# A change to a kernel

A Trainium2 kernel in raw Bass. Each change is traced through the code before it is run; then its result is given, and at the end why.

## The inputs

From the reference program:

~~~python
D_MODEL = 1024
BATCH = 1
SEQ = 1024
DEPTH = 1
DEC_BATCH = 1
DEC_SEQ = 256
PAST_LEN = 128
GRID_W = 64
WIN_H = 8
WIN_W = 16
NA_HEADS = 8
NA_HEAD_DIM = 64
D_NA = NA_HEADS * NA_HEAD_DIM
RWKV_HEADS = 8
RWKV_HEAD_DIM = 64
D_RWKV = RWKV_HEADS * RWKV_HEAD_DIM
DECAY_LORA = 64
ICLR_LORA = 64
GATE_LORA = 128
N_DIR = 2
D_FF = 4 * D_MODEL
N_BRANCH = 2
D_SHIFT = 3 * D_RWKV + N_DIR * DECAY_LORA + N_DIR * ICLR_LORA + GATE_LORA
D_IN = 3 * D_NA + D_SHIFT + N_BRANCH * D_MODEL
RMS_EPS = 1e-6
GN_EPS = 64e-5
kernel_name = 'hybrid_natten_rwkv7_encoder'
_drawn_inputs = setup_inputs
def setup_inputs(seed: int = 0) -> dict:
    key = jax.random.key(seed)
    ks = jax.random.split(key, 32)
    f32 = jnp.float32
    def nrm(k, shape, scale):
        return jax.random.normal(k, shape, f32) * scale
    return {
        'x_prompt': nrm(ks[0], (BATCH, SEQ, D_MODEL), 1.0),
        'x_sample': nrm(ks[1], (DEC_BATCH, DEC_SEQ, D_MODEL), 1.0),
        'w_in': nrm(ks[2], (DEPTH, D_MODEL, D_IN), D_MODEL ** -0.5),
        'b_gate': nrm(ks[3], (DEPTH, N_BRANCH * D_MODEL), 0.1),
        'rpb': nrm(ks[4], (DEPTH, NA_HEADS, 2 * WIN_H - 1, 2 * WIN_W - 1), 0.1),
        'mu_prev': jax.random.uniform(ks[5], (DEPTH, D_SHIFT), f32, 0.0, 0.5),
        'mu_next': jax.random.uniform(ks[6], (DEPTH, D_SHIFT), f32, 0.0, 0.5),
        'w0': jax.random.uniform(ks[7], (DEPTH, N_DIR, D_RWKV), f32, -6.0, -0.5),
        'w2': nrm(ks[8], (DEPTH, N_DIR, DECAY_LORA, D_RWKV), 0.1),
        'a0': nrm(ks[9], (DEPTH, N_DIR, D_RWKV), 0.1),
        'a2': nrm(ks[10], (DEPTH, N_DIR, ICLR_LORA, D_RWKV), 0.1),
        'g2': nrm(ks[11], (DEPTH, GATE_LORA, D_RWKV), GATE_LORA ** -0.5),
        'k_k': 0.85 + nrm(ks[12], (DEPTH, D_RWKV), 0.02),
        'k_a': 1.0 + nrm(ks[13], (DEPTH, D_RWKV), 0.02),
        'r_k': nrm(ks[14], (DEPTH, RWKV_HEADS, RWKV_HEAD_DIM), 0.1),
        'ln_w': 1.0 + nrm(ks[15], (DEPTH, D_RWKV), 0.02),
        'ln_b': nrm(ks[16], (DEPTH, D_RWKV), 0.02),
        'w_proj_a': nrm(ks[17], (DEPTH, D_NA, D_MODEL), D_NA ** -0.5),
        'w_proj_b': nrm(ks[18], (DEPTH, D_RWKV, D_MODEL), D_RWKV ** -0.5),
        'w_out': nrm(ks[19], (DEPTH, D_MODEL, D_MODEL), D_MODEL ** -0.5),
        'w_up': nrm(ks[20], (DEPTH, D_MODEL, D_FF), D_MODEL ** -0.5),
        'w_down': nrm(ks[21], (DEPTH, D_FF, D_MODEL), D_FF ** -0.5),
        'norm_pre_mix': 1.0 + nrm(ks[22], (DEPTH, D_MODEL), 0.02),
        'norm_post_mix': 1.0 + nrm(ks[23], (DEPTH, D_MODEL), 0.02),
        'norm_pre_ffn': 1.0 + nrm(ks[24], (DEPTH, D_MODEL), 0.02),
        'norm_post_ffn': 1.0 + nrm(ks[25], (DEPTH, D_MODEL), 0.02),
    }
def setup_inputs(seed=0):
    import zlib
    import numpy as np
    out = dict(_drawn_inputs(seed))
    spreads = {}
    factors = {'k_k': 10.674,
     'k_a': 3.349,
     'ln_w': 11.079,
     'ln_b': 12.224,
     'norm_post_mix': 10.631,
     'norm_pre_ffn': 39.087,
     'norm_post_ffn': 58.468,
     'rpb': 6.24}
    for name, (base, spread) in spreads.items():
        noise = np.random.default_rng([zlib.crc32(name.encode()), seed]).standard_normal(out[name].shape)
        drawn = base * np.exp(spread * noise) if base else spread * noise
        out[name] = __import__('jax').numpy.asarray(drawn.astype(out[name].dtype))
    for name, factor in factors.items():
        out[name] = (out[name] * factor).astype(out[name].dtype)
    return out
~~~

## The kernel

This version passes the check below. Parts that the changes do not touch are left out, as marked.

~~~python
import concourse.bass as bass
from concourse import mybir
from contextlib import ExitStack
import math
F32, F32R = mybir.dt.float32, mybir.dt.float32r
ACT = mybir.ActivationFunctionType
ALU = mybir.AluOpType
AX = mybir.AxisListType
P = 128
D = 1024
KD = D // P
TP, TS = 1024, 256
T = TP + TS
NT = T // P
GROUPS = ((0, 512), (512, 512), (1024, 256))
NG = len(GROUPS)
GRID_W = 64
WIN_H, WIN_W = 8, 16
HD = 64
CT = 4
D_SH = 1920
E_SH = D_SH // P
# ... lines 23 to 26 left out
NC = T // C
NC_P = TP // C
BT = 256
NB = T // BT
NB_P = TP // BT
GR = BT // C
STEPS = CT * NB
# ... lines 34 to 39 stand in the diff
NEG = -1e30
PM_MUP, PM_MUN, PM_BG, PM_G1, PM_G2 = 0, 15, 30, 46, 54
PM_RK = 62
NPC = 9
PM_EPS = PM_RK + CT * NPC
PM_ZERO = PM_EPS + 3
PM_N = PM_ZERO + 1
(W0A, W0B, A0A, A0B, K_K, K_A, R_K, LN_W, LN_B, K_1A) = range(10)
CN_ID, CN_ONES, CN_MEAN = 0, 128, 256
CN_HEADS, CN_ROWS = 384, 416
CN_N = 544
# ... lines 51 to 59 left out
def split_tiles(ctx, nc, name, shape):
    return [ctx.enter_context(nc.sbuf_tensor(f"{name}{part}", shape, mybir.dt.float32r))[
        tuple(slice(None) for _ in shape)] for part in ("h", "l")]
class Steps:
    def __init__(self, eng, sem, base=0):
        self.eng, self.sem, self.base, self.n = eng, sem, base, 0
# ... lines 66 to 70 left out
def products(nc, out, stationary, moving, first, last):
    pairs = ((0, 0), (0, 1), (1, 0))
    for n, (a, b) in enumerate(pairs):
        mm = nc.tensor.matmul(out, stationary[a], moving[b], start=first and n == 0,
                              stop=last and n == len(pairs) - 1)
    return mm
def zero_like(ap, zero):
    for _ in range(len(ap.shape) - 2):
        zero = zero.unsqueeze(1)
    return zero.to_broadcast(list(ap.shape))
def placed(nc, name, offset, shape, kind=F32):
    return nc.alloc_sbuf_tensor_at(name, shape, kind, offset=offset)[tuple(slice(None) for _ in shape)]
def carve(nc, regions):
    left = [list(r) for r in regions]
    def place(name, shape):
        size = -(-4 * math.prod(shape[1:]) // 32) * 32
        spot = next(r for r in left if r[1] - r[0] >= size)
# ... lines 88 to 94 stand in the diff
        def sem(n):
            sems.append(nc.alloc_semaphore("sc_" + n))
            return sems[-1]
# ... lines 98 to 101 left out
        joins = cs[:, CS_L:CS_L + LEVELS * 2 * C].rearrange("p (l t) -> p l t", l=LEVELS)
# ... lines 103 to 106 left out
        placed = slice(0, 32 * NG)
# ... lines 108 to 116 left out
        lw, cum, neg, icl, fac = (sb(f"sc_{n}", [P, 2, BT]) for n in ("lw", "cum", "neg", "icl", "fac"))
        by_chunk = lambda ap: ap.rearrange("p (n t) -> p n t", t=C)
        kk = [sb(f"sc_kk{n}", [P, T]) for n in range(2)]
        kds = [sb(f"sc_kds{n}", [P, T]) for n in range(2)]
        y = [sb(f"sc_y{n}", [P, T]) for n in range(2)]
        sq, bv = (sb(f"sc_{n}", [P, T]) for n in ("sq", "bv"))
# ... lines 123 to 125 left out
        XYS = [sb(f"sc_xy{h}", [P, HALF, 2, 2, C]) for h in range(2)]
        XY = [XYS[g // HALF][:, g % HALF, :, :, :] for g in range(GR)]
        AI, Q1, PT, UT = ([sb(f"sc_{n}{g}", [P, 2, C]) for g in range(GR)]
                          for n in ("ai", "q", "pt", "ut"))
        S = [sb(f"sc_s{n}", [P, 2, C]) for n in range(2)]
        kept = sb("sc_kept", [P, 2, C])
        ps = ctx.enter_context(nc.psum_tensor("sc_ps", [P, 8, 512], F32))
        units = lambda b, lo, n: ps[:, b, lo:lo + 2 * n].rearrange("p (u t) -> p u t", u=2)
        two_banks = lambda b: ps[:, b:b + 2, :].rearrange("p b t -> p (b t)")
        apart = lambda b, at: ps[:, b:b + 2, at:at + C]
        side_by_side = lambda b, at: two_banks(b)[:, at:at + 2 * C].rearrange("p (u t) -> p u t", u=2)
        Y_AT, X_AT = 0, 1
        level_bank = [g % HALF * 2 for g in range(GR)]
# ... lines 139 to 143 left out
        flips_out = ps[:, GRAM_BANK, 0:HALF * C].rearrange("p (g t) -> p g t", g=HALF)
        flip_out = [ps[:, GRAM_BANK, g % HALF * C:(g % HALF + 1) * C] for g in range(GR)]
# ... lines 146 to 152 left out
        neg_ready, exps_ready, prep_own, arr_ready, icl_used = (
# ... lines 154 to 157 left out
        first_ready, x1_ready, q_ps, q_ready, xy_ps, xy_ready = (
            sem("first"), sem("x1"), sem("q_ps"), sem("q"), sem("xy_ps"), sem("xy"))
        kept_ready, flip_ps, flipped = sem("kept"), sem("flip_ps"), sem("flipped")
        p_ps, p_ready, u_ps, u_ready, s_ps, s_ready, y_ps, y_ready = (
            sem("p_ps"), sem("p"), sem("u_ps"), sem("u"), sem("s_ps"), sem("s"), sem("y_ps"), sem("y"))
        sqk_ready, ss_ps, nrm_ready, rn_ready, rnb_ps, kk_ready = (
            sem("sqk"), sem("ss_ps"), sem("nrm"), sem("rn"), sem("rnb_ps"), sem("kk"))
        mean_ps, yc_ready, sqy_ready, var_ps, std_ready, rs_ready, rsb_ps, yn_ready = (
            sem("mean_ps"), sem("yc"), sem("sqy"), sem("var_ps"), sem("std"), sem("rs"),
            sem("rsb_ps"), sem("yn"))
# ... lines 168 to 174 stand in the diff
        across = lambda rows, u: other[rows.start] if u else rows
        col = lambda ct, n: params[:, PM_RK + ct * NPC + n:PM_RK + ct * NPC + n + 1]
        def chunk(u, g):
# ... lines 178 to 205 left out
        def nth(q, l, g):
            return ((q * 2 + g // HALF) * LEVELS + l) * HALF + g % HALF + 1
        def side_step(t):
            return divmod(t // 2 - 1 if t % 2 == 0 else t // 2, NB)
# ... lines 210 to 212 left out
        def _(sp):
            for ct in range(CT):
                sp.dma_start(wl[:, ct, :, :], lora[ct, :, :, :]).then_inc(lora_in[ct], 16)
                if ct == 0:
# ... lines 217 to 222 stand in the diff
            def prepare(q):
                ct, i = divmod(q, NB)
                a, r, b, k = (AR[q % 2][:, n, :, :] for n in range(4))
                raw_r, raw_k = sT[:, ct, :], sT[:, ct + CT, :]
                pool.wait_ge(icl_ready, q + 1)
                pool.wait_ge(cum_ready, 2 * q + 2)
                own.mark(nc.gpsimd.tensor_scalar(fac[:, :, :], icl[:, :, :], col(ct, K_A), k1a[:, ct:ct + 1],
# ... lines 230 to 234 left out
                own.wait()
                nc.gpsimd.tensor_tensor(k, fac[:, :, :], both_blocks(raw_k, i), ALU.mult).then_inc(icl_used, 1)
# ... lines 237 to 250 left out
                own.wait()
# ... lines 252 to 267 left out
                nc.gpsimd.tensor_tensor(r, both_blocks(raw_r, i), cum[:, :, :], ALU.mult).then_inc(arr_ready, 1)
            def prepare_first():
# ... lines 270 to 273 left out
                own.wait()
                own.mark(nc.gpsimd.tensor_tensor(k, fac[:, :, :], both_blocks(sT[:, CT, :], 0), ALU.mult))
                own.wait()
# ... lines 277 to 279 left out
                own.wait()
# ... lines 281 to 283 left out
                nc.gpsimd.tensor_copy(edge[0][:, :, 1], cum[:, 1, BT - C::-C]).then_inc(arr_ready, 1)
            def bonus_in(ct):
                pool.wait_ge(arr_ready, (ct + 1) * NB)
                nc.gpsimd.tensor_tensor(kds[ct % 2][:, :], sT[:, ct, :], kds[ct % 2][:, :], ALU.mult
                                        ).then_inc(rkk_ready, 1)
            def plus_bonus(ct):
                yt = y[ct % 2]
                pool.wait_ge(yn_ready, (ct + 1) * NG)
                pool.wait_ge(bv_ready, (ct + 1) * NG)
# ... lines 293 to 295 left out
            for q in range(STEPS):
                ct, i = divmod(q, NB)
                if q + 1 < STEPS:
# ... lines 299 to 305 left out
            bonus_in(CT - 1)
            for ct in range(CT - 1):
# ... lines 308 to 314 stand in the diff
                                        ).then_inc(wb_split, 1)
            c = CT - 1
            for p in range(NG):
# ... lines 318 to 324 stand in the diff
            def lora_products(q):
                ct, i = divmod(q, NB)
# ... lines 327 to 336 left out
            def gram_products(q, g):
                n = q * GR + g
                pe.wait_ge(arr_ready, q + 1)
# ... lines 340 to 375 left out
            def level_q(q, l, g):
                n = q * GR + g
                if l == 0:
                    pe.wait_ge(x1_ready, n + 1)
                    if n >= HALF:
                        pe.wait_ge(xy_ready, nth(q, 0, g) - HALF)
                else:
                    pe.wait_ge(xy_ready, nth(q, l - 1, g))
# ... lines 384 to 388 left out
            def level_xy(q, l, g):
                pe.wait_ge(q_ready, nth(q, l, g))
# ... lines 391 to 402 left out
                last.then_inc(xy_ps, 1)
            def state_in(q, g):
                i, n = q % NB, q * GR + g
                pe.wait_ge(tok_ready, n + 1)
                pe.wait_ge(xy_ready, nth(q, LEVELS - 1, g))
# ... lines 408 to 421 left out
            def solved(q, g):
# ... lines 423 to 429 left out
                last.then_inc(u_ps, 1)
# ... lines 431 to 622 left out
            pe.wait_ge(y_ready, STEPS * GR)
            pe.wait_ge(s_ready, STEPS * GR)
# ... lines 625 to 634 left out
            for n in range(2):
                pe.wait_ge(rs_ready, c * PARTS + (n + 1) * PARTS // 2)
                part = slice(n * 256, (n + 1) * 256)
                for p in range(NG):
                    at, w = part.start - in_piece(p).start, GROUPS[p][1]
                    if at >= 0:
                        last = nc.tensor.matmul(ps[:, p, at:at + 256], by_row[place(p), :], norms[1][place(p), part],
                                                start=True, stop=True)
                        if n:
# ... lines 644 to 649 stand in the diff
                ct = q // NB
                if n == 0:
                    act.wait_ge(z_ps, q + 1)
                    if q:
                        act.wait_ge(cum_ready, 2 * q)
                elif q == 1:
                    act.wait_ge(arr_ready, 1)
# ... lines 657 to 677 left out
            def k_norm(ct, bank):
                act.wait_ge(ss_ps, ct + 1)
                nc.scalar.activation(norms[0][placed, :], ps[placed, bank, :], ACT.Sqrt,
                                     bias=params[placed, PM_EPS + 2:PM_EPS + 3]).then_inc(nrm_ready, 1)
            def y_std(ct, bank):
                act.wait_ge(var_ps, ct + 1)
                nc.scalar.activation(norms[1][placed, :], ps[placed, bank, :], ACT.Sqrt, scale=1.0 / HD,
                                     bias=params[placed, PM_EPS + 1:PM_EPS + 2]).then_inc(std_ready, 1)
# ... lines 686 to 705 left out
            def level_copy(q, l, g):
                act.wait_ge(xy_ps, nth(q, l, g))
# ... lines 708 to 715 left out
            def u_copy(q, g):
                act.wait_ge(u_ps, q * GR + g + 1)
# ... lines 718 to 796 left out
            def high_half(ct):
                act.wait_ge(out_ready, (ct + 1) * NG)
                act.wait_ge(arr_ready, STEPS)
                nc.scalar.activation(ob[0][:, ct, :], sT[:, ct, :], ACT.Copy).then_inc(ob_high, 1)
            c = CT - 1
            high_half(0)
            high_half(1)
# ... lines 804 to 813 stand in the diff
                act.wait_ge(out_ready, c * NG + p + 1)
                nc.scalar.activation(ob[0][:, c, piece(p)], sT[:, c, piece(p)], ACT.Copy).then_inc(ob_high, 1)
        @block.vector
        def _(dve):
# ... lines 818 to 822 left out
            def cumulate(q, u):
                way = slice(None) if u == 0 else slice(None, None, -1)
                dve.wait_ge(lw_ready, q + 1)
                if q:
                    dve.wait_ge(arr_ready, q)
# ... lines 828 to 870 left out
            def inverse(ready, turn, norm, done):
                dve.wait_ge(ready, turn + 1)
                nc.vector.reciprocal(norm[placed, :], norm[placed, :]).then_inc(done, PARTS)
            def inverse_part(ready, turn, norm, done, k):
                dve.wait_ge(ready, turn + 1)
                part = slice(k * C, (k + 1) * C)
                nc.vector.reciprocal(norm[placed, part], norm[placed, part]).then_inc(done, 1)
# ... lines 878 to 882 left out
            def normed_y(ct, p, bank):
                yt = y[ct % 2]
                dve.wait_ge(rsb_ps, ct * NG + turn_of(ct, p) + 1)
                nc.vector.scalar_tensor_tensor(yt[:, piece(p)], yt[:, piece(p)], col(ct, LN_W),
                                               ps[:, bank, 0:GROUPS[p][1]], ALU.mult, ALU.mult
                                               ).then_inc(yn_ready, 1)
            def bonus_out(ct, p, bank):
                dve.wait_ge(bonus_ps, ct * NG + turn_of(ct, p) + 1)
                nc.vector.tensor_tensor(bv[:, piece(p)], sT[:, ct + 2 * CT, piece(p)],
                                        ps[:, bank, 0:GROUPS[p][1]], ALU.mult).then_inc(bv_ready, 1)
# ... lines 893 to 897 left out
            def gated(ct, p, bank):
                dve.wait_ge(t_ready, ct + 1)
                dve.wait_ge(gate_ps, ct * NG + turn_of(ct, p) + 1)
                nc.vector.scalar_tensor_tensor(sT[:, ct, piece(p)], y[ct % 2][:, piece(p)], col(ct, LN_B),
                                               ps[:, bank, 0:GROUPS[p][1]], ALU.add, ALU.mult
                                               ).then_inc(out_ready, 1)
# ... lines 904 to 927 left out
            def join(q, l, g):
                dve.wait_ge(q_ps, nth(q, l, g))
                nc.vector.tensor_tensor(Q1[g][:, :, :], q_out[g],
                                        joins[:, l, :].rearrange("p (u t) -> p u t", u=2), ALU.mult
                                        ).then_inc(q_ready, 1)
# ... lines 933 to 1027 left out
            dve.wait_ge(y_ready, STEPS * GR)
# ... lines 1029 to 1031 left out
            for n in range(2):
                part = slice(n * 256, (n + 1) * 256)
                nc.vector.reciprocal(norms[1][placed, part], norms[1][placed, part]).then_inc(rs_ready, PARTS // 2)
            for p in range(NG):
                bonus_out(c, p, EXTRA[p])
            for p in range(NG):
                yt = y[c % 2][:, piece(p)]
                normed_y(c, p, p)
                dve.wait_ge(yn_ready, c * NG + p + 1)
# ... lines 1041 to 1043 left out
                dve.wait_ge(gate_ps, c * NG + p + 1)
                nc.vector.tensor_tensor(sT[:, c, piece(p)], yt, ps[:, GATE_BANK[p], 0:GROUPS[p][1]], ALU.mult
                                        ).then_inc(out_ready, 1)
    nc.clear_and_free_semaphores(sems)
    nc.all_engine_barrier()
def front(nc, a, params, cn, ident, st, H, sT, bias, at_s, at_r, v_even, v_odd):
    E_QK, NDR, NX = 2 * CT, 2 * WIN_H - 1, 4
    with ExitStack() as ctx:
# ... lines 1052 to 1054 left out
        sem = lambda n: ctx.enter_context(nc.semaphore("fr_" + n))
# ... lines 1056 to 1068 left out
        ps = ctx.enter_context(nc.psum_tensor("fr_ps", [P, 8, 512], F32))
# ... lines 1070 to 1082 left out
        def _(sp):
# ... lines 1084 to 1094 left out
            sp.dma_start(params[:, :], a["params"]).then_inc(params_in, 16)
# ... lines 1096 to 1247 left out
def attention(nc, params, w_in, bias, v_even, v_odd, ident, qk, oT, at_r, gate_w, gate_raw):
# ... lines 1249 to 1256 left out
    NB = 4
# ... lines 1258 to 1260 left out
    with ExitStack() as ctx:
        zero = params[:, PM_ZERO:PM_ZERO + 1]
        put = lambda n, floats, shape: placed(nc, "at_" + n, at_r + 4 * (NODD * CT * P + floats), shape)
        sem = lambda n: ctx.enter_context(nc.semaphore("at_" + n))
# ... lines 1265 to 1267 left out
        st = [put(f"st{j}", (NB + 2) * 512 + 2 * GRID_W + 8 * j, [P, 4]) for j in range(NB)]
# ... lines 1269 to 1271 left out
        q_ready, scores, biased, exped, summed, normed = (
# ... lines 1273 to 1280 left out
        def _(pool):
# ... lines 1282 to 1291 left out
            for p in range(CT):
                for r, (q0, k0, nk, dr) in enumerate(ROWS):
                    n, j = p * NR + r, r % 2
                    pool.wait_ge(scores, n + 1)
                    nc.gpsimd.tensor_copy(qb[j][:, ::-1], qk[:, p, q0:q0 + GRID_W]).then_inc(q_ready, 1)
# ... lines 1297 to 1300 left out
        def _(pe):
# ... lines 1302 to 1304 left out
            for p in range(CT):
                for step in range(NR + 3):
                    if step < NR:
                        q0, k0, nk, dr = ROWS[step]
                        n, j = p * NR + step, step % 2
                        pe.wait_ge(q_ready, n + 1)
# ... lines 1311 to 1340 left out
        def _(act):
            act.sem_inc(exped, NB)
            act.sem_inc(turned_c, 2)
            with act.Fori(0, CT) as p:
                for step in range(NR + 2):
                    if step < NR:
                        nk, n, b = ROWS[step][2], p * NR + step, step % NB
                        act.wait_ge(biased, n + 3)
                        nc.scalar.activation(pr[b][:, 0:nk], pr[b][:, 0:nk], ACT.Exp, scale=-1.0, bias=st[b][:, 1:2],
                                             accum_out=st[b][:, 2:3]).then_inc(exped, 1)
# ... lines 1351 to 1358 left out
        def _(dve):
            dve.sem_inc(biased, 2)
            dve.sem_inc(o_ready, 2)
            for p in range(CT):
                for step in range(NR + 3):
                    if step < NR:
# ... lines 1365 to 1368 left out
                        nc.vector.tensor_tensor_reduce(
                            pr[b][:, 0:nk], s_ps[j][:, 0:nk],
                            bias[:, bass.ds(p, 1), dr * GRID_W:dr * GRID_W + nk].squeeze(1), -HD ** -0.5, 3.0e38,
                            ALU.add, ALU.min, st[b][:, 1:2]).then_inc(biased, 1)
                    if 1 <= step <= NR:
# ... lines 1374 to 1376 left out
                        nc.vector.reciprocal(st[b][:, 3:4], st[b][:, 2:3]).then_inc(summed, 1)
# ... lines 1378 to 1391 left out
def gates_and_shifted(nc, w_in, w_proj, params, H, sT, at_s, at_r, w, w_raw, gm_dram):
# ... lines 1393 to 1395 left out
    with ExitStack() as ctx:
        zero = params[:, PM_ZERO:PM_ZERO + 1]
        put = lambda n, floats, shape, kind=F32, base=at_r: placed(nc, "gp_" + n, base + 4 * floats, shape, kind)
        sem = lambda n: ctx.enter_context(nc.semaphore("gp_" + n))
# ... lines 1400 to 1404 left out
        ps = ctx.enter_context(nc.psum_tensor("gp_ps", [P, 8, 512], F32))
# ... lines 1406 to 1414 left out
        raw_ready, c0_ready, own_scaled, prev_added, shifted, lora_done = (
            sem("raw"), sem("c0"), sem("own"), sem("prev"), sem("shifted"), sem("lora"))
# ... lines 1417 to 1426 left out
        def _(sp):
# ... lines 1428 to 1432 left out
            with nc.allow_non_contiguous_dma(reason="half rows of the projection"):
                sp.dma_start(wa_raw, w_proj[:, :, 0:CT * P].rearrange("c p n -> p c n")).then_inc(wa_in, 16)
            for c in range(KD):
# ... lines 1436 to 1439 left out
                sp.dma_start(gm_dram[c, :, :, :], gm[c % 2][:, :, :]).then_inc(stored[c % 2], 16)
# ... lines 1441 to 1491 left out
        def _(act):
# ... lines 1493 to 1511 left out
            for i in range(E_SH):
# ... lines 1513 to 1519 left out
                if i == 4:
                    act.wait_ge(shifted, 3)
                    nc.scalar.activation(sT[:, E_GL, :], sT[:, E_GL, :], ACT.Sigmoid).then_inc(lora_done, 1)
                    nc.scalar.activation(sT[:, E_WL, :], sT[:, E_WL, :], ACT.Tanh).then_inc(lora_done, 1)
            act.wait_ge(lora_done, 2)
        @block.vector
        def _(dve):
# ... lines 1527 to 1534 left out
            nc.vector.tensor_tensor(c0[:, :], params[:, PM_MUP:PM_MUP + E_SH],
                                    params[:, PM_MUN:PM_MUN + E_SH], ALU.add).then_inc(c0_ready, 1)
# ... lines 1537 to 1549 left out
            for i, e in enumerate(ORDER):
                j = i % 2
                for region, (lo, hi) in enumerate(((0, TP), (TP, T))):
# ... lines 1553 to 1557 left out
                    nc.vector.scalar_tensor_tensor(
                        acc[j][:, lo + 1:hi], raw[j][:, lo:hi - 1], params[:, PM_MUP + e:PM_MUP + e + 1],
                        acc[j][:, lo + 1:hi], ALU.mult, ALU.add).then_inc(prev_added, 1)
                    dve.wait_ge(prev_added, n)
                    nc.vector.scalar_tensor_tensor(
                        sT[:, e, lo:hi - 1], raw[j][:, lo + 1:hi], params[:, PM_MUN + e:PM_MUN + e + 1],
# ... lines 1564 to 1579 stand in the diff
        wo_raw = in_r("wor", 0, [P, KD, D])
        wu_raw = [in_r(f"wur{m}", KD * D + (2 * m + 1) * D, [P, D]) for m in range(FT)]
        xs = [in_s(f"xs{j}", j * D, [P, D]) for j in range(2)]
# ... lines 1583 to 1596 left out
        mg_in = [sem(f"mg_in{c}") for c in range(KD)]
        wb_in = [sem(f"wb_in{j}") for j in range(4)]
        wo_in = [sem(f"wo_in{k}") for k in range(KD)]
        wbh_done, wb_split, woh_done, wo_split = sem("wbh"), sem("wb"), sem("woh"), sem("wo")
        m_gemm, scaled_b, m_sum, m_high, m_low = (
            sem("m_gemm"), sem("scaled_b"), sem("m_sum"), sem("m_high"), sem("m_low"))
# ... lines 1603 to 1618 left out
        NU, ND, NW = FT * NG, NT * 2, 2 * FT
# ... lines 1620 to 1623 left out
        nth = lambda g, m, b: g * NU + order[g].index((m, b))
# ... lines 1625 to 1632 left out
        def _(sp):
            def load_wb(c):
                if c >= 4:
                    sp.wait_ge(m_gemm, (c - 3) * NG)
                sp.dma_start(wb_raw[c % 4], w_proj[c, :, CT * P:2 * CT * P]).then_inc(wb_in[c % 4], 16)
            def load_mg(c):
                for n, part in enumerate((part_a, part_b)):
                    sp.dma_start(part[:, c, :], gm_dram[c, :, n, :]).then_inc(mg_in[c], 16)
            def load_wo(k):
                sp.dma_start(wo_raw[:, k, :], w_out[:, k, :]).then_inc(wo_in[k], 16)
            def load_w(g, m):
# ... lines 1644 to 1646 left out
                    src = w_up[g * FT + m, :, :]
                else:
                    if g:
# ... lines 1650 to 1666 stand in the diff
                sp.dma_start(xs[n], x[n, :, :]).then_inc(x_in[n], 16)
            for m in range(FT):
                load_w(0, m)
# ... lines 1670 to 1694 left out
        def _(pool):
            for c in range(KD):
                for g, (t0, tn) in enumerate(GROUPS):
                    u = c * NG + g
                    pool.wait_ge(m_high, u + 1)
                    own = slice(t0, t0 + tn)
# ... lines 1701 to 1715 left out
                pool.wait_ge(f_scaled, n + 1)
                pool.wait_ge(x1_in[n % 2], (n // 2 + 1) * 16)
                nc.gpsimd.tensor_tensor(f[:, n, :], f[:, n, :], xr[n % 2], ALU.add).then_inc(summed, 1)
# ... lines 1719 to 1738 stand in the diff
                    for k in range(KD):
                        if n == 0 and h == 0:
                            pe.wait_ge(wo_split, k + 1)
                        last = products(nc, pg[n % 2][:, h * 512:(h + 1) * 512],
                                        [m[:, k, n * P:(n + 1) * P] for m in H],
                                        [w[:, k, h * 512:(h + 1) * 512] for w in wo], k == 0, k == KD - 1)
                last.then_inc(gemm, 1)
            def turn(n):
                pe.wait_ge(xn_ready, n + 1)
                if n == 0:
                    pe.wait_ge(scaled_b, KD * NG)
# ... lines 1750 to 1755 left out
            def up_unit(g, m, b):
                t0, tn = GROUPS[b]
                pe.wait_ge(split, g * NW + m + 1)
                if g == 0:
                    pe.wait_ge(h_ready, min((t0 + tn) // P, NT))
# ... lines 1761 to 1771 left out
            for g in range(FG):
# ... lines 1773 to 1779 left out
                for n in range(NT):
                    pe.wait_ge(g_ready, max(nth(g, m, group_of(n)) for m in range(FT)) + 1)
                    for h in range(2):
# ... lines 1783 to 1785 left out
                        for m in range(FT):
                            last = products(nc, ps[:, 4 + d % 4, :], [t[:, m, n * P:(n + 1) * P] for t in G],
                                            [w[:, h * 512:(h + 1) * 512] for w in wd[m]], m == 0, m == FT - 1)
                        last.then_inc(down, 1)
# ... lines 1790 to 1797 stand in the diff
                    nc.scalar.activation(H[0][:, c, t0:t0 + tn], part_b[:, c, t0:t0 + tn], ACT.Copy
                                         ).then_inc(m_high, 1)
# ... lines 1800 to 1803 left out
            nc.scalar.preload_act_table(ACT.Sqrt)
            eps = params[:, PM_EPS:PM_EPS + 1]
            for n in range(NT):
# ... lines 1807 to 1810 left out
                nc.scalar.activation(s[:, 1:2], s[:, 0:1], ACT.Sqrt, scale=1.0 / D, bias=eps).then_inc(rms1, 1)
# ... lines 1812 to 1814 left out
                nc.scalar.activation(s[:, 4:5], s[:, 3:4], ACT.Sqrt, scale=1.0 / D, bias=eps).then_inc(rms2, 1)
            def high_of(g, u):
                m, b = order[g][u]
                t0, tn = GROUPS[b]
# ... lines 1819 to 1823 left out
                nc.scalar.activation(G[0][:, m, t0:t0 + tn], sq[v % 2][:, 0:tn], ACT.Copy).then_inc(g_high, 1)
            for g in range(FG):
                for u in range(NU + 1):
                    if u < NU:
# ... lines 1828 to 1832 left out
                        nc.scalar.activation(rl[v % 2][:, 0:tn], ps[:, b, 0:tn], ACT.Relu).then_inc(relu, 1)
                    if u >= 1:
                        high_of(g, u - 1)
            for n in range(NT):
                s = st[:, n, :]
# ... lines 1838 to 1841 left out
                act.wait_ge(f_squared, n + 1)
                nc.scalar.activation(s[:, 7:8], s[:, 6:7], ACT.Sqrt, scale=1.0 / D, bias=eps).then_inc(rms, 1)
# ... lines 1844 to 1860 stand in the diff
                dve.wait_ge(turned, n + 1)
                if n:
                    dve.wait_ge(h_ready, n)
                nc.vector.tensor_tensor(
                    hb, pt[n % 2].rearrange("p (k t) -> p k t", k=KD),
                    params[:, PM_G2:PM_G2 + KD].unsqueeze(2).to_broadcast([P, KD, P]),
                    ALU.mult).then_inc(hb_ready, 1)
                dve.wait_ge(hb_ready, n + 1)
                own = slice(n * P, (n + 1) * P)
                nc.vector.tensor_copy(H[0][:, :, own], hb).then_inc(h_high, 1)
                dve.wait_ge(h_high, n + 1)
                nc.vector.tensor_tensor(H[1][:, :, own], hb, H[0][:, :, own].bitcast(F32), ALU.subtract
                                        ).then_inc(h_ready, 1)
# ... lines 1874 to 1895 left out
            def low_of(g, u):
                m, b = order[g][u]
                t0, tn = GROUPS[b]
                v = g * NU + u
                dve.wait_ge(g_high, v + 1)
                nc.vector.tensor_tensor(G[1][:, m, t0:t0 + tn], sq[v % 2][:, 0:tn],
                                        G[0][:, m, t0:t0 + tn].bitcast(F32), ALU.subtract).then_inc(g_ready, 1)
            def add(g, d):
# ... lines 1904 to 1906 left out
                own = f[:, n, h * 512:(h + 1) * 512]
                if g:
                    dve.wait_ge(added, v - ND + 1)
                    nc.vector.tensor_tensor(own, own, ps[:, 4 + v % 4, :], ALU.add).then_inc(added, 1)
                else:
                    nc.vector.tensor_copy(own, ps[:, 4 + v % 4, :]).then_inc(added, 1)
            def scale(n):
                s = st[:, n, :]
                dve.wait_ge(rms, n + 1)
                nc.vector.reciprocal(s[:, 8:9], s[:, 7:8]).then_inc(inv, 1)
                dve.wait_ge(inv, n + 1)
                nc.vector.scalar_tensor_tensor(f[:, n, :], f[:, n, :], s[:, 8:9], gain2, ALU.mult, ALU.mult
# ... lines 1919 to 1924 stand in the diff
                        if v >= 2:
                            dve.wait_ge(g_ready, v - 1)
                        nc.vector.tensor_tensor(sq[v % 2][:, 0:tn], rl[v % 2][:, 0:tn], rl[v % 2][:, 0:tn], ALU.mult
# ... lines 1928 to 1935 stand in the diff
                if g == LAST:
                    dve.wait_ge(gain_in[1], 16)
# ... lines 1938 to 1943 left out
def encoder(nc, a, out):
    dram = lambda n, s: nc.dram_tensor(n, s, F32).ap()
    x1_dram, gm_dram = dram("x1_dram", [T, D]), dram("gm_dram", [KD, P, 2, T])
    with ExitStack() as ctx:
        sb = lambda n, s: ctx.enter_context(nc.sbuf_tensor(n, s, F32))
        params, cn, st = sb("params", [P, PM_N]), sb("cn", [P, CN_N]), sb("stats", [P, NT, 9])
        ident, ones, mean, by_row = (cn[:, c:c + P] for c in (CN_ID, CN_ONES, CN_MEAN, CN_ROWS))
        by_heads = cn[:, CN_HEADS:CN_HEADS + 32]
        at_h = -(-nc.sbuf_base // 32) * 32
        at_s = at_h + 2 * KD * T * 4
        at_r = at_s + E_SH * T * 4
        at_wb = at_r + KD * D * 4
        at_end = nc.sbuf_usable_end // 32 * 32
        H = split_tiles(ctx, nc, "h", [P, KD, T])
        sT = sb("sT", [P, E_SH, T])
        half = CT * P
        wb = [[placed(nc, f"wb{j}{part}", at_wb + (2 * j + n) * half * 4, [P, half], F32R)
# ... lines 1961 to 1966 stand in the diff
        v_odd = placed(nc, "v_odd", at_r, [P, (TP - GRID_W) // P, half])
        at_gw = [at_end - 2 * D * 4, at_end - 4 * D * 4, at_r + (5 * T + 16) * 4]
        gate_w = [[placed(nc, f"gw{j}{part}", at + n * D * 4, [P, D], F32R) for n, part in enumerate("hl")]
                  for j, at in enumerate(at_gw)]
        gate_raw = [placed(nc, f"gwr{j}", at + D * 4, [P, D]) for j, at in enumerate(at_gw)]
        front(nc, a, params, cn, ident, st, H, sT, bias, at_s, at_r, v_even, v_odd)
        attention(nc, params, a["w_in"], bias, v_even, v_odd, ident, qk, sT[:, 0:CT, :], at_r, gate_w, gate_raw)
# ... lines 1974 to 1981 stand in the diff
    heads = np.kron(np.eye(2, dtype=np.float32), np.ones((HD, HD), np.float32))
    by_heads, by_row = np.zeros((P, 32), np.float32), np.zeros((P, P), np.float32)
    by_heads[:, 0:2] = heads[:, 0:P:HD]
    for p in range(NG):
        by_row[32 * p:32 * p + 2, :] = heads[0:P:HD, :]
    cn = np.concatenate([eye, heads, heads / HD, by_heads, by_row], axis=1)
    reset = np.ones(BT, np.float32)
# ... lines 1989 to 1992 left out
    before = [s < t, s > t]
# ... lines 1994 to 2008 left out
def host_layout(a):
# ... lines 2010 to 2021 left out
    params = np.concatenate([col(a["mu_prev"][0]), col(a["mu_next"][0]), col(a["b_gate"][0]),
                             col(a["norm_pre_mix"][0]), col(a["norm_pre_ffn"][0]), per_pair, eps], axis=1)
    w2, a2, g2 = (a[n][0].reshape(P, CT, P).transpose(1, 0, 2) for n in ("w2", "a2", "g2"))
    lora = np.zeros((CT, P, 5, P), np.float32)
# ... lines 2026 to 2058 left out
~~~

## The check

Each version is built for the chip and then run in the instruction-level simulator with its race detector on. The run must end, and the outputs must be finite and agree with the reference within bounds. A version can fail by a data race, a semaphore race, a deadlock, NaN or inf, wrong values, a read of memory that it has not written, or a refusal by the build. The simulator fills memory that was never written with NaN and refuses most reads of bytes that still belong to an earlier tile.

## Change 1, to the kernel above

~~~diff
--- before.py
+++ after.py
@@ -34,6 +34,9 @@
 HALF = GR // 2
 PAIRS = STEPS * 2
 P_BANK, U_BANK, GRAM_BANK, TOK_BANK = 4, 5, 6, 7
+MERGE_BANKS = (P_BANK, U_BANK, 0, TOK_BANK, 1, 2, 3, GRAM_BANK)
+AHEAD_MG, AHEAD_WB = 3, 3
+AHEAD_UNITS = 4
 LEVELS = 5
 DECAY = -0.6065306597126334
 RMS_EPS, GN_EPS, KK_EPS = 1e-6, 64e-5, 1e-12
@@ -88,7 +91,8 @@
         spot[0] += size
         return nc.alloc_sbuf_tensor_at(name, shape, F32, offset=spot[0] - size)
     return place
-def scan_mixer(nc, lora, params, cn_scan, w_proj, ident, ones, mean, by_heads, by_row, sT, ob, regions, wb, wb_raw):
+def scan_mixer(nc, lora, params, cn_scan, w_proj, ident, ones, mean, by_heads, by_row, sT, ob, regions, wb, wb_raw,
+               merge_parts, gm_dram):
     with ExitStack() as ctx:
         sb = carve(nc, regions)
         sems = []
@@ -168,7 +172,8 @@
         rk_ready, rkk_ready, bonus_ps, bv_ready, t_ready, gate_ps, out_ready = (
             sem("rk"), sem("rkk"), sem("bonus_ps"), sem("bv"), sem("t"), sem("gate_ps"), sem("out"))
         ob_high, ob_low, wbh_done, wb_split = sem("obh"), sem("obl"), sem("wbh"), sem("wb")
-        wb_in = [sem(f"wb_in{j}") for j in range(2)]
+        wb_in = [sem(f"wb_in{j}") for j in range(AHEAD_WB)]
+        mg_in = [sem(f"mg_in{c}") for c in range(AHEAD_MG)]
         block = ctx.enter_context(nc.Block())
         heads = (slice(0, HD), slice(HD, P))
         other = {0: heads[1], HD: heads[0]}
@@ -217,6 +222,19 @@
                     sp.dma_start(cs[:, :], cn_scan).then_inc(cs_in, 16)
             for j in range(2):
                 sp.dma_start(wb_raw[j], w_proj[j, :, CT * P:2 * CT * P]).then_inc(wb_in[j], 16)
+            sp.wait_ge(arr_ready, STEPS)
+            sp.wait_ge(q_ready, nth(STEPS - 1, LEVELS - 1, GR - 1))
+            for c in range(AHEAD_MG):
+                if c == 2:
+                    sp.wait_ge(gate_ps, (CT - 1) * NG)
+                for n in range(2):
+                    sp.dma_start(merge_parts[n][:, c, :], gm_dram[c, :, n, :]).then_inc(mg_in[c], 16)
+            sp.wait_ge(xy_ps, nth(STEPS - 1, LEVELS - 1, GR - 1))
+            sp.wait_ge(u_ps, STEPS * GR)
+            for j in range(2, AHEAD_WB):
+                sp.dma_start(wb_raw[j], w_proj[j, :, CT * P:2 * CT * P]).then_inc(wb_in[j], 16)
+            for c in range(AHEAD_MG):
+                sp.wait_ge(mg_in[c], 32)
         @block.gpsimd
         def _(pool):
             own = Steps(pool, prep_own)
@@ -308,7 +326,7 @@
                 pool.wait_ge(ob_high, ct + 1)
                 nc.gpsimd.tensor_tensor(ob[1][:, ct, :], sT[:, ct, :], ob[0][:, ct, :].bitcast(F32), ALU.subtract
                                         ).then_inc(ob_low, 1)
-            for j in range(2):
+            for j in range(AHEAD_WB):
                 high, low = wb[j]
                 pool.wait_ge(wbh_done, j + 1)
                 nc.gpsimd.tensor_tensor(low, wb_raw[j], high.bitcast(F32), ALU.subtract
@@ -318,7 +336,7 @@
                 pool.wait_ge(ob_high, c + p + 1)
                 nc.gpsimd.tensor_tensor(ob[1][:, c, piece(p)], sT[:, c, piece(p)], ob[0][:, c, piece(p)].bitcast(F32),
                                         ALU.subtract).then_inc(ob_low, 1)
-            pool.wait_ge(wb_split, 2)
+            pool.wait_ge(wb_split, AHEAD_WB)
             pool.wait_ge(ob_low, c + NG)
         @block.tensor
         def _(pe):
@@ -644,6 +662,16 @@
                             last.then_inc(rsb_ps, 1)
             pe.wait_ge(bv_ready, c * NG + 1)
             full(GATE_BANK[2], wl[:, c, 4, :], sT[:, E_GL, :], 2, gate_ps)
+            pe.wait_ge(ob_low, c)
+            free = ((bv_ready, c * NG + 2), (bv_ready, c * NG + 3), (yn_ready, c * NG + 1), (out_ready, c * NG + 1))
+            for u in range(AHEAD_UNITS):
+                m, g = divmod(u, NG)
+                t0, tn = GROUPS[g]
+                pe.wait_ge(wb_split, m + 1)
+                pe.wait_ge(*free[u])
+                for k in range(c):
+                    products(nc, ps[:, MERGE_BANKS[u], 0:tn], [w[:, k * P:(k + 1) * P] for w in wb[m]],
+                             [o[:, k, t0:t0 + tn] for o in ob], k == 0, False)
         @block.scalar
         def _(act):
             def lora_tanh(q, n):
@@ -804,10 +832,10 @@
             for p in range(NG):
                 y_square(c, p)
             act.wait_ge(arr_ready, STEPS)
-            nc.scalar.activation(fac[:, 0, 0:1], params[:, PM_ZERO:PM_ZERO + 1], ACT.Sqrt)
+            nc.scalar.activation(kept[:, 0, 0:1], params[:, PM_ZERO:PM_ZERO + 1], ACT.Sqrt)
             y_std(c, GRAM_BANK)
             high_half(2)
-            for j in range(2):
+            for j in range(AHEAD_WB):
                 act.wait_ge(wb_in[j], 16)
                 nc.scalar.activation(wb[j][0], wb_raw[j], ACT.Copy).then_inc(wbh_done, 1)
             for p in range(NG):
@@ -1564,16 +1592,15 @@
                         acc[j][:, lo:hi - 1], ALU.mult, ALU.add)
                 nc.vector.tensor_copy(sT[:, e, TP - 1:T:TS], acc[j][:, TP - 1:T:TS]).then_inc(shifted, 1)
             dve.wait_ge(shifted, E_SH)
-def merge_and_feed_forward(nc, a, params, ident, st, H, ob, wb, wb_raw, at_h, at_s, at_r, gm_dram, x1_dram, out):
+def merge_and_feed_forward(nc, a, params, ident, st, H, ob, wb, wb_raw, merge_parts, at_s, at_r, gm_dram, x1_dram, out):
     w_proj, w_out, gains, w_up, w_down = (a[n] for n in ("w_proj", "w_out", "gains", "w_up", "w_down"))
     with ExitStack() as ctx:
         zero = params[:, PM_ZERO:PM_ZERO + 1]
         sem = lambda n: ctx.enter_context(nc.semaphore("ff_" + n))
         ps = ctx.enter_context(nc.psum_tensor("ff_ps", [P, 8, 512], F32))
-        in_h = lambda n, floats, shape, kind=F32: placed(nc, "ff_" + n, at_h + 4 * floats, shape, kind)
         in_s = lambda n, floats, shape, kind=F32: placed(nc, "ff_" + n, at_s + 4 * floats, shape, kind)
         in_r = lambda n, floats, shape, kind=F32: placed(nc, "ff_" + n, at_r + 4 * floats, shape, kind)
-        part_a, part_b = (in_h(f"m{n}", n * KD * T, [P, KD, T]) for n in range(2))
+        part_a, part_b = merge_parts
         wo = [in_s("woh", 2 * CT * T, [P, KD, D], F32R), in_r("wol", 0, [P, KD, D], F32R)]
         wu = [[in_r(f"wu{m}{part}", KD * D + (2 * m + n) * D, [P, D], F32R) for n, part in enumerate("hl")]
               for m in range(FT)]
@@ -1650,17 +1677,15 @@
                         sp.wait_ge(down, g * ND)
                     src = w_down[g * FT + m - FT, :, :]
                 sp.dma_start(w_raw[m], src).then_inc(w_ld[m], 16)
-            load_mg(0)
-            load_wb(2)
-            load_mg(1)
             load_wb(3)
             load_wo(0)
-            for c in range(2, KD):
+            load_mg(3)
+            for c in range(4, KD):
+                load_wo(c - 3)
                 load_mg(c)
-                load_wo(c - 1)
-                if c + 2 < KD:
-                    load_wb(c + 2)
-            load_wo(KD - 1)
+                load_wb(c)
+            for k in range(KD - 3, KD):
+                load_wo(k)
             sp.wait_ge(m_gemm, KD * NG)
             sp.dma_start(gain, gains[0, :].partition_broadcast(P)).then_inc(gain_in[0], 16)
             for n in range(2):
@@ -1719,20 +1744,20 @@
         @block.tensor
         def _(pe):
             for c in range(KD):
-                if c >= 2:
-                    pe.wait_ge(wb_split, c - 1)
+                if c >= AHEAD_WB:
+                    pe.wait_ge(wb_split, c - AHEAD_WB + 1)
                 for g, (t0, tn) in enumerate(GROUPS):
                     u = c * NG + g
                     if u >= 8:
                         pe.wait_ge(scaled_b, u - 7)
-                    for k in range(CT):
-                        last = products(nc, ps[:, u % 8, 0:tn], [w[:, k * P:(k + 1) * P] for w in wb[c % 4]],
+                    for k in range(CT - 1 if u < AHEAD_UNITS else 0, CT):
+                        last = products(nc, ps[:, MERGE_BANKS[u % 8], 0:tn], [w[:, k * P:(k + 1) * P] for w in wb[c % 4]],
                                         [o[:, k, t0:t0 + tn] for o in ob], k == 0, k == CT - 1)
                     last.then_inc(m_gemm, 1)
             def project(n):
                 pe.wait_ge(m_low, (KD - 1) * NG + group_of(n) + 1)
                 if n < 2:
-                    pe.wait_ge(scaled_b, 18 + 2 * n)
+                    pe.wait_ge(scaled_b, 21 + 2 * n)
                 else:
                     pe.wait_ge(scaled, n - 1)
                 for h in range(2):
@@ -1790,8 +1815,8 @@
         @block.scalar
         def _(act):
             for c in range(KD):
-                if c + 2 < KD:
-                    act.wait_ge(wb_in[(c + 2) % 4], (1 if c < 4 else 2) * 16)
+                if AHEAD_WB <= c + 2 < KD:
+                    act.wait_ge(wb_in[(c + 2) % 4], (2 if c + 2 >= AHEAD_WB + 4 else 1) * 16)
                     nc.scalar.activation(wb[(c + 2) % 4][0], wb_raw[(c + 2) % 4], ACT.Copy).then_inc(wbh_done, 1)
                 for g, (t0, tn) in enumerate(GROUPS):
                     act.wait_ge(m_sum, c * NG + g + 1)
@@ -1844,17 +1869,18 @@
         @block.vector
         def _(dve):
             for c in range(KD):
-                dve.wait_ge(mg_in[c], 32)
+                if c >= AHEAD_MG:
+                    dve.wait_ge(mg_in[c], 32)
                 for g, (t0, tn) in enumerate(GROUPS):
                     u = c * NG + g
                     own, part = part_b[:, c, t0:t0 + tn], part_a[:, c, t0:t0 + tn]
                     dve.wait_ge(m_gemm, u + 1)
-                    nc.vector.tensor_tensor(own, own, ps[:, u % 8, 0:tn], ALU.mult).then_inc(scaled_b, 1)
+                    nc.vector.tensor_tensor(own, own, ps[:, MERGE_BANKS[u % 8], 0:tn], ALU.mult).then_inc(scaled_b, 1)
                     dve.wait_ge(scaled_b, u + 1)
                     nc.vector.tensor_tensor(own, own, part, ALU.add).then_inc(m_sum, 1)
-                    if g == 0 and c + 2 < KD:
+                    if g == 0 and AHEAD_WB <= c + 2 < KD:
                         high, low = wb[(c + 2) % 4]
-                        dve.wait_ge(wbh_done, c + 1)
+                        dve.wait_ge(wbh_done, c + 3 - AHEAD_WB)
                         nc.vector.tensor_tensor(low, wb_raw[(c + 2) % 4], high.bitcast(F32), ALU.subtract
                                                 ).then_inc(wb_split, 1)
             def finish(n):
@@ -1919,6 +1945,8 @@
                                                ).then_inc(f_scaled, 1)
             for g in range(FG):
                 for u in range(NU + 1):
+                    if g == 0 and u == 1:
+                        finish(NT - 1)
                     if u < NU:
                         v, tn = g * NU + u, GROUPS[order[g][u][1]][1]
                         dve.wait_ge(relu, v + 1)
@@ -1928,8 +1956,6 @@
                                                 ).then_inc(squared, 1)
                     if u >= 1:
                         low_of(g, u - 1)
-                    if g == 0 and u == 1:
-                        finish(NT - 1)
                 if g == 0:
                     for j in range(2):
                         dve.wait_ge(x_out[j], NT // 2 * 16)
@@ -1961,6 +1987,7 @@
                for n, part in enumerate("hl")] for j in range(4)]
         wb_raw = [placed(nc, f"wbr{j}", at_wb + (2 * j + 1) * half * 4, [P, half]) for j in range(4)]
         ob = [placed(nc, f"ob{part}", at_s + slot * T * 4, [P, CT, T], F32R) for part, slot in (("h", CT), ("l", 0))]
+        merge_parts = [placed(nc, f"mg{n}", at_h + n * KD * T * 4, [P, KD, T]) for n in range(2)]
         qk = sT[:, 0:2 * CT, :]
         bias = sT[:, 2 * CT:2 * CT + 3, :].rearrange("p n t -> p (n t)").rearrange("p (n k) -> p n k", n=CT)
         v_even = placed(nc, "v_even", at_s + (2 * CT + 3) * T * 4, [P, NT, half])
@@ -1974,8 +2001,8 @@
         gates_and_shifted(nc, a["w_in"], a["w_proj"], params, H, sT, at_s, at_r, gate_w, gate_raw, gm_dram)
         regions = [(at_h, at_s), (at_r, at_wb), (at_wb + 4 * half * 4, at_end)]
         scan_mixer(nc, a["lora"], params, a["cs"], a["w_proj"], ident, ones, mean, by_heads, by_row, sT,
-                   ob, regions, wb, wb_raw)
-        merge_and_feed_forward(nc, a, params, ident, st, H, ob, wb, wb_raw, at_h, at_s, at_r, gm_dram, x1_dram, out)
+                   ob, regions, wb, wb_raw, merge_parts, gm_dram)
+        merge_and_feed_forward(nc, a, params, ident, st, H, ob, wb, wb_raw, merge_parts, at_s, at_r, gm_dram, x1_dram, out)
 def host_constants():
     import numpy as np
     eye = np.eye(P, dtype=np.float32)
~~~

### Trace

1. Hunks in order.
   - Constants: `MERGE_BANKS = (4, 5, 0, 7, 1, 2, 3, 6)`, `AHEAD_MG, AHEAD_WB = 3, 3`, `AHEAD_UNITS = 4`.
   - Scan: new arguments, three `wb_in`, three `mg_in`.
   - Scan SP: early loads of `merge_parts` c=0..2 and `wb_raw[2]`.
   - Scan Pool and ACT: `wb` loops go from 2 to 3; the table preload writes `kept` instead of `fac`.
   - Scan PE: four partial merge units (k=0..2) in banks 4, 5, 0, 7.
   - Merge: SP load order, PE banks and start k, `scaled_b` thresholds, ACT/DVE `wb` counts, `mg_in` wait, `finish(NT - 1)` moved.
   - Encoder: `merge_parts` placed at `at_h`.

2. What memory do the early loads hit? T=1280, so a c slice is 5120 bytes. Part 0 covers at_h+0..15360; part 1 covers at_h+40960..56320. The scan carves its buffers from `(at_h, at_s)`, so these overlay scan buffers. The SP waits are `arr_ready` 20 and the last `q_ready`; c=2 also waits `gate_ps` 9. With GR=4 and HALF=2, nth(19,4,3) = ((38+1)*5+4)*2+1+1 = 400, and 20*4*5 = 400, so that is the final value, met only when every join has finished.

3. Is anything still live under those bytes? Most allocation lines before `lw` are left out, so exact offsets cannot be fixed. The waits point to dead users: `arr_ready` 20 ends Pool's use of `fac`, `cum` and `icl`; the last join ends `joins` in `cs`. The `gate_ps` 9 wait suits `wl` slices of ct 0..2. The ct=3 gate weight is read much later by `full(GATE_BANK[2], wl[:, c, 4, :], ...)`. Its slice sits 9728 bytes into `wl`, so it stays clear of byte 15360 if `wl` begins at or above 5632. That start is not shown. This remains the main risk.

4. `fac` to `kept`: the ACT preload used to write `fac` after `arr_ready`, which would collide with a DMA into `fac`'s bytes. It now writes `kept[:, 0, 0:1]`. Can `kept` be in use? The write follows the last `y_square`, and PE's closing products follow `pe.wait_ge(s_ready, STEPS * GR)`, so the state updates are over. The lines using `kept` are left out, but no later state step exists.

5. `wb[2]`: high half at at_wb+8192, low/raw at at_wb+10240. Region three starts exactly at at_wb+8192, so slot 2 overlays scan buffers. The two `XYS` buffers are HALF*2*2*64 floats, 2048 bytes each, and are among the late allocations. SP waits `xy_ps` 400 and `u_ps` 80 before loading. PE completes matmuls in order, by the Trainium skill's TensorE page, so the level and solve reads are done. ACT writes the high half only after `wb_in[2]` 16, inheriting those waits. Pool overwrites raw with low only after `wbh_done` 3. The residents of those bytes are not printed; the waits match solver buffers.

6. Does the new scan code deadlock? PE waits `ob_low` 3, which needs Pool's ct=2 subtract, hence ACT's `high_half(2)`, hence `out_ready` 9 and the `std` of already issued products. `wb_split` 1 and 2 come from Pool after ACT's copies. `bv_ready` 11 and 12, `yn_ready` 10 and `out_ready` 10 come from DVE on bonus, `rsb` and gate products issued before this loop; the third gate product directly precedes it. ACT's tail copies and Pool's tail do not wait for the new products. No cycle appears.

7. Are the four banks free? Unit 2 uses bank 0, read by `normed_y(c, 0, 0)` and released by `yn_ready` 10. Units 0 and 1 use 4 and 5, released by `bv_ready` 11 and 12, which fits EXTRA[1] and EXTRA[2]. Unit 3 uses bank 7, released by `out_ready` 10, which fits GATE_BANK[0]. The two tables are left out, so the match is inferred from the waits.

8. Do partial sums survive? In the scan, k=0 has start=True; k=1,2 accumulate. In the merge, u=0..3 run k=3 with `k == 0` false, so they add. The units map to (m,g) = (0,0), (0,1), (0,2), (1,0), and merge u=3 is c=1, g=0: same weights, columns and bank. Between them no other product targets 4, 5, 0 or 7. The Trainium skill's PSUM page says the bits persist and only TensorE changes them. The scan products carry no increment, but their first reader comes after `m_gemm` of a later matmul on PE, which completes in order.

9. Merge `wb` counts. Loads are 3,4,5,6,7 into slots 3,0,1,2,3. ACT waits 16 for c+2=3..6 and 32 for 7, correct. DVE at c=1 waits `wbh_done` 1, at c=5 it waits 5. PE at c=3 waits `wb_split` 1, at c=7 waits 5. Slot 0 is refilled only after `m_gemm` 3, so PE has finished c=0 with it. Slot 2 has no prior merge load, so counting 6 as its first is right.

10. SP order: `wo` 0, then 1..4 inside the loop, then 5..7; mg 3 then 4..7; wb 3 then 4..7. Each appears once. `load_wb(7)` waits `m_gemm` 12, reachable since of the wb loads PE c=3 needs only wb 3, loaded first. DVE at c=4 needs mg 4, queued before `load_wb(4)`. For c<3 the removed `mg_in` wait is replaced by SP's `mg_in[c]` 32 at the scan's end and the following barrier.

11. `project` banks: units 16..23 lie in 4,5,0,7,1,2,3,6. If `pg[0]` spans banks 0,1, the later unit is 20, so `scaled_b` 21. If `pg[1]` spans 2,3, units 21 and 22 need 23, and 21+2 = 23. `turn(0)` waits all 24. The thresholds agree with the old 18 and 20 under the old mapping.

12. `finish(NT - 1)` now precedes DVE's u=1 relu wait. Could PE's last turn need the square of u=1? ACT's relu of v=0,1 precedes any need for that square, and `finish` waits `turned`, not relu. PE's interleave is left out; a turn placed within the first units still gets through. Its h_ready arrives earlier, which only releases PE.

13. Weighing: counters, accumulation and deadlock checks close. The riskiest access is the early DMA over scan buffers; `sp.wait_ge(arr_ready, STEPS)`, the `q_ready` wait and the c=2 `gate_ps` wait are the lines that close it, subject to unseen offsets. The likely failure, if any, would be a data race there. The forecast is a pass.

Verdict before the run: it passes the check (chance of passing: 76 in 100).

### Result

The version read memory that it had not written, or went out of bounds.

~~~text
RuntimeError: Attempt to read data for psum tensor ff_ps (id: 10) accessed memory that's potentially conflicting with
  - sc_ps (line 136, 
~~~

## Trying a fix

The message, cut after "(line 136, ", says a read through `ff_ps` met bytes still belonging to `sc_ps`; line 136 of the failing version is the `sc_ps` allocation. The new loop in `scan_mixer` leaves sums over k=0..2 in banks 4, 5, 0 and 7 through `sc_ps`. That tensor ends with the scan's `ExitStack`, and the merge allocates `ff_ps` over the same eight banks. For u=0..3 it starts at k=3, so `k == 0` is false, nothing restarts the group, and the add reads the old tensor's bytes. `range(CT - 1 if u < AHEAD_UNITS else 0, CT)` set it off. Step 8 followed banks and bits, not tensor ownership. A repair needs one PSUM tensor living across both phases. Allocating it in `encoder` after `gates_and_shifted` keeps the early units; restarting at k=0 would discard them.

~~~diff
--- before.py
+++ after.py
@@ -93,5 +93,5 @@
     return place
 def scan_mixer(nc, lora, params, cn_scan, w_proj, ident, ones, mean, by_heads, by_row, sT, ob, regions, wb, wb_raw,
-               merge_parts, gm_dram):
+               merge_parts, gm_dram, ps):
     with ExitStack() as ctx:
         sb = carve(nc, regions)
@@ -134,5 +134,4 @@
         S = [sb(f"sc_s{n}", [P, 2, C]) for n in range(2)]
         kept = sb("sc_kept", [P, 2, C])
-        ps = ctx.enter_context(nc.psum_tensor("sc_ps", [P, 8, 512], F32))
         units = lambda b, lo, n: ps[:, b, lo:lo + 2 * n].rearrange("p (u t) -> p u t", u=2)
         two_banks = lambda b: ps[:, b:b + 2, :].rearrange("p b t -> p (b t)")
@@ -1593,10 +1592,10 @@
                 nc.vector.tensor_copy(sT[:, e, TP - 1:T:TS], acc[j][:, TP - 1:T:TS]).then_inc(shifted, 1)
             dve.wait_ge(shifted, E_SH)
-def merge_and_feed_forward(nc, a, params, ident, st, H, ob, wb, wb_raw, merge_parts, at_s, at_r, gm_dram, x1_dram, out):
+def merge_and_feed_forward(nc, a, params, ident, st, H, ob, wb, wb_raw, merge_parts, at_s, at_r, gm_dram, x1_dram, out,
+                           ps):
     w_proj, w_out, gains, w_up, w_down = (a[n] for n in ("w_proj", "w_out", "gains", "w_up", "w_down"))
     with ExitStack() as ctx:
         zero = params[:, PM_ZERO:PM_ZERO + 1]
         sem = lambda n: ctx.enter_context(nc.semaphore("ff_" + n))
-        ps = ctx.enter_context(nc.psum_tensor("ff_ps", [P, 8, 512], F32))
         in_s = lambda n, floats, shape, kind=F32: placed(nc, "ff_" + n, at_s + 4 * floats, shape, kind)
         in_r = lambda n, floats, shape, kind=F32: placed(nc, "ff_" + n, at_r + 4 * floats, shape, kind)
@@ -2001,7 +2000,9 @@
         gates_and_shifted(nc, a["w_in"], a["w_proj"], params, H, sT, at_s, at_r, gate_w, gate_raw, gm_dram)
         regions = [(at_h, at_s), (at_r, at_wb), (at_wb + 4 * half * 4, at_end)]
+        ps = ctx.enter_context(nc.psum_tensor("mix_ps", [P, 8, 512], F32))
         scan_mixer(nc, a["lora"], params, a["cs"], a["w_proj"], ident, ones, mean, by_heads, by_row, sT,
-                   ob, regions, wb, wb_raw, merge_parts, gm_dram)
-        merge_and_feed_forward(nc, a, params, ident, st, H, ob, wb, wb_raw, merge_parts, at_s, at_r, gm_dram, x1_dram, out)
+                   ob, regions, wb, wb_raw, merge_parts, gm_dram, ps)
+        merge_and_feed_forward(nc, a, params, ident, st, H, ob, wb, wb_raw, merge_parts, at_s, at_r, gm_dram, x1_dram, out,
+                               ps)
 def host_constants():
     import numpy as np
~~~

Partial sums, closing products and DVE reads now name one tensor, `mix_ps`, so no ownership changes between the phases. Its 8 banks fit because earlier PSUM tensors are likely released when their functions return. Shapes, banks, semaphores and instruction order stay the same. The SBUF data carried over already uses shared `merge_parts`, `wb` and `ob` handles. What remains is a race or value fault in the early DMAs or merge counts that the first message hid. A pass is more likely than not. Chance of passing: 85 in 100.

The patched version passed the check.

The run confirms one PSUM tensor for both phases, here `mix_ps`, and the early loads, counts and moved `finish(NT - 1)` pass with it. The patch only quiets the check: banks, matmuls and waits are as before, nothing of the change is given up, and no chip ran it. No run tested those other hunks alone. The forecast's release of earlier PSUM tensors can be read in the printed code for `front` and `gates_and_shifted`, whose tensors are entered in an `ExitStack` of their own; for `attention` it rests on lines left out. No other place needs mending.

## Why change 1 failed

The deciding rule comes from the check, "refuses most reads of bytes that still belong to an earlier tile". Before the change each merge unit began at k=0 with `k == 0` passed as `first`, so its bank was overwritten through the merge's own tensor before anything read it.

On a chip, the Trainium skill's PSUM page says data and written bits belong to physical PSUM and persist, and only TensorE changes the bits. The failure is therefore the checker's alone (not run on a chip).

The trace in hindsight. Step 8 went wrong. It asked "Do partial sums survive?" and answered with "same weights, columns and bank", the persistence of bits on the chip and the absence of other products in those banks. It assumed that equal bank numbers meant one tensor. The scan's allocation stands in the printed code as `"sc_ps", [P, 8, 512]` and the merge's as `"ff_ps", [P, 8, 512]`, and the change leaves both in place, so the case could be decided from the page.

Step 13 named a data race over the scan's SBUF buffers as the likely failure. No run reported one, and the patched version keeps those early loads. Its statement that the accumulation check closes, and so its forecast of a pass, repeat the fault of step 8. Step 12 rests on an interleave of PE that is left out; the move of `finish(NT - 1)` also stays in the patched version. The counts in steps 2, 5, 9 and 11 hold on recount, as far as the printed lines go.

To carry over. When a change carries a PSUM accumulation from one phase into the next, check that both phases reach the bank through the same tensor, since a matmul without `start` adds to what the bank holds where the written bits are set, and the simulator tracks which tensor owns those bytes.
